# A change to a kernel

A Trainium2 kernel in raw Bass. Each change is traced through the code before it is run; then its result is given, and at the end why.

## The inputs

From the reference program:

~~~python
D_MODEL = 1024
BATCH = 1
SEQ = 256
DEPTH = 2
DEC_BATCH = 8
DEC_SEQ = 8
PAST_LEN = 2048
PAGE_SIZE = 128
D_MIX = D_MODEL
D_A = D_MIX // 2
N_A = 64
H_A = D_A // N_A
D_B = D_MIX - D_A
H_B = 4
DK_B = D_B // H_B
R_W = 64
R_A = 64
R_G = 128
RWKV_COLS = 3 * D_A + R_W + R_A + R_G
MLSTM_COLS = 4 * D_B + 2 * H_B
IN_COLS = RWKV_COLS + MLSTM_COLS
RWKV_SPLITS = [D_A, 2 * D_A, 3 * D_A, 3 * D_A + R_W, 3 * D_A + R_W + R_A]
MLSTM_SPLITS = [2 * D_B, 3 * D_B, 4 * D_B, 4 * D_B + H_B]
CONV_W = 4
CHUNK = 64
D_FF = 2816
ALPHA = (2.0 * DEPTH) ** 0.25
BETA = (8.0 * DEPTH) ** -0.25
LN_EPS = 1e-5
GN_EPS = 64e-5
MH_EPS = 1e-6
kernel_name = 'hymba_rwkv7_mlstm_macaron_deepnorm_step'
~~~

The reference program's inputs, by name, type and shape:

~~~text
x_prompt: float32 [1, 256, 1024]
x_sample: float32 [8, 8, 1024]
state_shift: float32 [2, 8, 1792]
state_wkv: float32 [2, 8, 8, 64, 64]
state_conv: float32 [2, 8, 3, 1024]
state_C: float32 [2, 8, 4, 128, 128]
state_n: float32 [2, 8, 4, 128]
state_m: float32 [2, 8, 4]
ffn1_wg: float32 [2, 1024, 2816]
ffn1_wu: float32 [2, 1024, 2816]
ffn1_wd: float32 [2, 2816, 1024]
ln1_g: float32 [2, 1024]
ln1_b: float32 [2, 1024]
w_in: float32 [2, 1024, 3848]
mu_shift: float32 [2, 1792]
w0: float32 [2, 512]
w2: float32 [2, 64, 512]
a0: float32 [2, 512]
a2: float32 [2, 64, 512]
g2: float32 [2, 128, 512]
k_k: float32 [2, 512]
k_a: float32 [2, 512]
r_k: float32 [2, 8, 64]
gn_g: float32 [2, 512]
gn_b: float32 [2, 512]
conv_w: float32 [2, 4, 1024]
conv_b: float32 [2, 1024]
i_bias: float32 [2, 4]
f_bias: float32 [2, 4]
mh_g: float32 [2, 512]
w_out: float32 [2, 1024, 1024]
ln2_g: float32 [2, 1024]
ln2_b: float32 [2, 1024]
ffn2_wg: float32 [2, 1024, 2816]
ffn2_wu: float32 [2, 1024, 2816]
ffn2_wd: float32 [2, 2816, 1024]
ln3_g: float32 [2, 1024]
ln3_b: float32 [2, 1024]
~~~

## The kernel

This version passes the check below. Parts that the changes do not touch are left out, as marked.

~~~python
import math
from contextlib import ExitStack
import concourse.bass as bass
from concourse import mybir
ALU = mybir.AluOpType
ACT = mybir.ActivationFunctionType
F32 = mybir.dt.float32
F32R = mybir.dt.float32r
AX_X = mybir.AxisListType.X
P = 128
NEG = -1e30
E_HALF = math.exp(-0.5)
class Signal:
    def __init__(self, sem, n, head=0):
        self.sem, self.n, self.head = sem, n, head
    def by(self, L, k):
        return L * self.n + (self.head + k)
def hymba_kernel(nc, I, O):
# ... lines 19 to 22 left out
    T = TP + TS
# ... lines 24 to 32 left out
    KT = DM // P
# ... lines 34 to 58 left out
    LOOK = 3
# ... lines 60 to 66 left out
    with ExitStack() as ctx:
        def sb(name, shape, dt=F32):
            return ctx.enter_context(nc.sbuf_tensor(name, shape, dt))
# ... lines 70 to 75 left out
        ring = sb("ring", [P, 2 * RS * KT * P])
# ... lines 77 to 80 left out
        with ExitStack() as split:
            xh = split.enter_context(nc.sbuf_tensor("xh", [P, KT, T], F32R))
            xl = split.enter_context(nc.sbuf_tensor("xl", [P, KT, T], F32R))
# ... lines 84 to 100 left out
        early = gbias[0:1, 3:4]
# ... lines 102 to 116 left out
        scratch = sb("scratch", [P, SCW])
# ... lines 118 to 126 left out
        FB = 16000 + RCOLS + 2 * DB
        silu = area(FB, 2, T)
        hval = area(FB + 2 * T, 2, T)
        sq = area(FB + 4 * T, KT, T)
# ... lines 131 to 222 left out
        bank = [ctx.enter_context(nc.psum_tensor(f"bank{i}", [P, 512], F32)) for i in range(8)]
# ... lines 224 to 230 left out
        x_turned = signal("x_turned", 0, KT)
        x0_ready = signal("x0_ready", 0, KT)
        x0_hi = signal("x0_hi", 0, KT)
        x0_low = signal("x0_low", 0, KT)
# ... lines 235 to 251 left out
        vrows_in = signal("vrows_in", 16 * 17)
# ... lines 253 to 803 left out
        def rwkv_tile_previous(act, L, t):
            n = RT[t]
            act.wait_ge(used.sem, used.by(L, WI + t + 1))
            if t == 0:
                act.wait_ge(vec_ready.sem, vec_ready.by(L, 1))
            b, mu = bank[t % RS], vec[:, V_MU + n:V_MU + n + 1]
            act.activation(tails[:, :, n], b[:, TP - 1:T:ST], ACT.Copy)
            act.activation(rm[:, n, 1:TP], b[:, 0:TP - 1], ACT.Identity, scale=mu)
            act.activation(seqs(rm[:, n, TP:T])[:, :, 1:ST], seqs(b[:, TP:T])[:, :, 0:ST - 1], ACT.Identity,
                           scale=mu).then_inc(prev_ready.sem, 1)
        def mlstm_tile_out(act, L, t):
            kind, n = MT[t - NRW]
            act.wait_ge(used.sem, used.by(L, WI + t + 1))
            b = bank[t % RS]
            if kind == "v":
                last = act.activation(mv[:, n, :], b[:, 0:T], ACT.Copy)
            elif kind == "o":
                last = act.activation(og[:, n, :], b[:, 0:T], ACT.Copy)
            else:
                act.activation(pq[n][:, LEAD:S0C], b[:, 0:TP], ACT.Copy)
                act.activation(hist(pq[n])[:, :, LEAD:SEG], seqs(b[:, TP:T]), ACT.Copy)
                last = act.activation(ends[:, :, :, n], b[:, TP - ST:T].rearrange("p (s t) -> p s t", t=ST)[
                    :, :, ST - LEAD:ST], ACT.Copy)
            last.then_inc(out_ready.sem, 1)
        def silu_of(act, L, n):
            act.wait_ge(conv_ready.sem, conv_ready.by(L, n + 1))
            c = cq[n % NCQ]
            act.activation(qk[:, n, 0:TP], c[:, 0:TP], ACT.Silu)
            act.activation(seqs(qk[:, n, TP:T]), hist(c)[:, :, 0:ST], ACT.Silu).then_inc(qk_ready.sem, 1)
        def lora_out(act, L, pair):
            act.wait_ge(lora_mm.sem, lora_mm.by(L, pair + 1))
            for i in range(2):
                j = 2 * pair + i
                act.activation(lw[:, j, :], bank[4 + i][:, 0:T], ACT.Sigmoid, bias=vec[:, V_W0 + j:V_W0 + j + 1])
                last = act.activation(aa[:, j, :], bank[6 + i][:, 0:T], ACT.Sigmoid,
                                      bias=vec[:, V_A0 + j:V_A0 + j + 1])
            last.then_inc(lora_ready.sem, 1)
        def scaled_keys(act, L):
            act.wait_ge(shift_ready.sem, shift_ready.by(L, 2 + NJ))
            for j in range(NJ):
                act.activation(kk[:, j, :], rm[:, NJ + j, :], ACT.Identity, scale=vec[:, V_KK + j:V_KK + j + 1])
            act.drain()
            act.activation(kksq[:, :, :], kk[:, :, :], ACT.Square).then_inc(kk_sq.sem, 1)
        def copy_gate(act, L):
            act.wait_ge(lora_mm.sem, lora_mm.by(L, 3))
            for j in range(NJ):
# ... lines 850 to 855 stand in the diff
            act.activation(e1[:, :, :], cum[:, :, :], ACT.Exp, scale=-E_HALF).then_inc(exp_ready.sem, 1)
        def logarithms(act, L):
            act.drain()
            act.activation(row[:, 2, :], row[:, 2, :], ACT.Ln, bias=ones[0:HB, 0:1]).then_inc(lnf_ready.sem, 1)
            act.wait_ge(kk_norm2.sem, kk_norm2.by(L, 1))
            act.activation(kksq[:, :, :], kksq[:, :, :], ACT.Ln)
            act.drain()
            act.activation(kksq[:, :, :], kksq[:, :, :], ACT.Exp, scale=-0.5).then_inc(kk_norm.sem, 1)
        def second_exponents(act, L):
            act.wait_ge(cumx_ready.sem, cumx_ready.by(L, 1))
            act.activation(e2[:, :, :], e2[:, :, :], ACT.Exp, scale=-E_HALF).then_inc(exp_ready.sem, 1)
            act.activation(lw[:, :, :], cum[:, :, :], ACT.Exp, scale=E_HALF).then_inc(exp_ready.sem, 1)
        def copy_gate_columns(act, L):
            act.wait_ge(cols_turned.sem, cols_turned.by(L, 1))
            act.activation(n0[:, :, :], bank[4][:, 64:64 + SB * HB].rearrange("p (b h) -> p b h", b=SB), ACT.Copy)
            for n in range(NTT):
                rows = TT[n][1]
                src = bank[4][0:rows, n * 3 * HB:(n + 1) * 3 * HB].rearrange("p (q h) -> p q h", q=3)
                act.activation(cols[0:rows, n, 0, :], src[:, 0, :], ACT.Copy)
                last = act.activation(cols[0:rows, n, 1:3, :], src[:, 1:3, :], ACT.Exp)
            last.then_inc(cols_ready.sem, 1)
        def copy_keys(act, L, n):
            rows = TT[n][1]
            act.wait_ge(kv_turned.sem, kv_turned.by(L, n + 1))
            for h in range(HB):
                last = act.activation(kt[0:rows, n, h, :], bank[4 + n][0:rows, h * DK:(h + 1) * DK], ACT.Identity,
                                      scale=cols[0:rows, n, 2, h:h + 1])
            last.then_inc(kv_ready.sem, 1)
        def copy_values(act, L, n):
            rows = TT[n][1]
            act.wait_ge(kv_turned.sem, kv_turned.by(L, NTT + n + 1))
            act.activation(va[0:rows, n, :, 0:DK], bank[(7, 4, 5)[n]][0:rows, :].rearrange("p (h d) -> p h d", h=HB),
                           ACT.Copy).then_inc(kv_ready.sem, 1)
        def output_gate(act, L):
            act.activation(og[:, :, :], og[:, :, :], ACT.Sigmoid)
            act.drain()
            for h in range(HB):
                last = act.activation(og[:, h, :], og[:, h, :], ACT.Identity, scale=vec[:, V_MH + h:V_MH + h + 1])
            last.then_inc(og_ready.sem, 1)
        def tile_weights(act, L, n):
            rows = TT[n][1]
            act.wait_ge(tile_mm.sem, tile_mm.by(L, n + 1))
            if n:
                act.activation(rexp[:, 0:HB * rows], bank[5][:, 0:HB * rows], ACT.Exp)
            act.wait_ge(wlog_ready.sem, wlog_ready.by(L, n + 1))
            act.activation(wexp[0:rows, :, 0:rows], wexp[0:rows, :, 0:rows], ACT.Exp).then_inc(wexp_ready.sem, 1)
        def copy_nums(act, L, n):
            rows = TT[n][1]
            act.wait_ge(num_mm.sem, num_mm.by(L, n + 1))
            act.activation(num[0:rows, n, 0:3, :], bank[4][0:rows, 0:3 * (DK + 1)].rearrange("p (h d) -> p h d", h=3),
                           ACT.Copy)
            act.activation(num[0:rows, n, 3, :], bank[5][0:rows, 0:DK + 1], ACT.Copy).then_inc(num_ready.sem, 1)
# ... lines 908 to 913 left out
        def copy_side(act, L, k):
            act.wait_ge(side_mm.sem, side_mm.by(L, k + 1))
            b = bank[7]
            if k < VALUES:
                last = act.activation(tail[:, :], b[0:(SB + 1) * NRW, 0:P], ACT.Copy)
            elif k < KEYS:
                for q in range(2):
                    rows = PART[1 - q]
                    last = act.activation(uv[rows, k - VALUES, :, q, :], heads4(b)[rows], ACT.Copy)
            elif k < RVS:
                c, q = (k - KEYS) // 2, (k - KEYS) % 2
                last = act.activation(bkt[c][:, :, q, :], heads4(b), ACT.Copy)
            elif k < ENDS:
                chunks_ = RV[k - RVS]
                last = act.activation(yr[:, slot(chunks_[0]):slot(chunks_[-1]) + 1, :, :].rearrange(
                    "p c j v -> p (c j v)"), b[:, 0:len(chunks_) * NJ * NA], ACT.Copy)
            elif k < MEMS:
                for i, (s0_, s1_) in enumerate(END_ROWS):
                    rows = slice(0, (s1_ - s0_) * END_BLOCK)
                    last = act.activation(ctail[rows, i, :], b[rows, i * P:(i + 1) * P], ACT.Copy)
            else:
                i = k - MEMS
                last = act.activation(s0[:, 2 * i:2 * i + 2, :, :].rearrange("p b j v -> p (b j v)"), b[:, :],
                                      ACT.Copy)
            last.then_inc(side_copied.sem, 1)
        def copy_growth(act, L, n):
            lv, c = LEVELS[n]
            act.wait_ge(x_mm.sem, x_mm.by(L, n + 1))
            for q in range(2):
                rows = slice(0, P) if lv < NLV[c] - 1 else PART[1 - q]
                last = act.activation(xx[rows, c, q, :, :].rearrange("p j s -> p (j s)"),
                                      bank[growth_bank(n) + q][rows, 0:NJ * CH], ACT.Copy)
# ... lines 946 to 957 left out
        def copy_memory(act, L, i):
            j = MEMORIES[i]
            act.wait_ge(ss_mm.sem, ss_mm.by(L, i + 2))
            act.activation(wkv_out[:, :, j, :], bank[4 + j][:, :].rearrange("p (b k) -> p b k", b=SB),
                           ACT.Copy).then_inc(sw_ready.sem, 1)
        def scalar_recurrence(act, L, split_hi):
            for c in range(NPC):
                if c == 2:
                    act.wait_ge(samples_mm.sem, samples_mm.by(L, 1))
                    act.activation(s0sum[:, :, :, :].rearrange("p j s t -> p (j s t)"), bank[3][:, :],
                                   ACT.Copy).then_inc(s0sum_ready.sem, 1)
                if c == 3:
                    act.wait_ge(samples_mm.sem, samples_mm.by(L, 3))
                    act.activation(uv[PART[1], NPC, :, 1, :], heads4(bank[3])[PART[1]],
                                   ACT.Copy).then_inc(us_ready.sem, 1)
                act.wait_ge(u_mm.sem, u_mm.by(L, c + 1))
                act.activation(uv[PART[1], c, :, 1, :], heads4(bank[1])[PART[1]], ACT.Copy).then_inc(u_ready.sem, 1)
                if c == 3:
                    act.wait_ge(samples_mm.sem, samples_mm.by(L, 4))
                    act.activation(yr[:, slot(NPC), :, :], heads4(bank[3]), ACT.Copy).then_inc(ys_ready.sem, 1)
# ... lines 978 to 980 left out
                act.activation(yr[:, slot(c), :, :], heads4(bank[2]), ACT.Copy).then_inc(y_ready.sem, 1)
                if c == 1:
                    act.wait_ge(left_done.sem, left_done.by(L, NLEFT))
                    act.activation(xh[:, NJ:KT, :], og[:, :, :], ACT.Copy).then_inc(yb_hi.sem, 1)
            deviations(act, L, 3)
            act.wait_ge(ss_mm.sem, ss_mm.by(L, 1))
            act.activation(pwkv_out[:, :, :], heads4(bank[1]), ACT.Copy).then_inc(sw_ready.sem, 1)
# ... lines 988 to 992 left out
            for n in range(LOOK):
                split_hi(WO + n)
# ... lines 995 to 997 left out
            for j in range(NJ):
                act.wait_ge(ya_ready.sem, ya_ready.by(L, j + 1))
                act.activation(xh[:, j, :], ya[:, j, :], ACT.Copy).then_inc(ya_hi.sem, 1)
                if j == 0:
                    copy_memory(act, L, 3)
        def scalar_mixers(act, L, split_hi):
# ... lines 1004 to 1021 left out
            scalar_recurrence(act, L, split_hi)
# ... lines 1023 to 1058 left out
        def gate_sums(dve, L):
            tt, stt, ts = dve.tensor_tensor, dve.scalar_tensor_tensor, dve.tensor_scalar
            dve.wait_ge(lnf_ready.sem, lnf_ready.by(L, 1))
            stt(out=row[:, 1, :], in0=row[:, 1, :], scalar=0.0, in1=row[:, 2, :], op0=ALU.min, op1=ALU.subtract)
# ... lines 1063 to 1065 left out
            tt(row[:, 0, :], row[:, 0, :], row[:, 3, :], ALU.subtract)
# ... lines 1067 to 1083 left out
            tt(seqs(row[:, 6, TP:T]), per_seq(lim[:, 8:8 + SB]), seqs(m_[:, TP:T]), ALU.subtract)
            stt(out=row[:, 1, :], in0=b_, scalar=-1.0, in1=m_, op0=ALU.mult, op1=ALU.subtract)
            for at in (0, P):
                ts(row[:, 2, at:at + P], g_[:, at:at + P], m_[:, at + P - 1:at + P], LOG_KSCALE, ALU.subtract, ALU.add)
            stt(out=seqs(row[:, 2, TP:T]), in0=seqs(g_[:, TP:T]), scalar=LOG_KSCALE,
                in1=per_seq(m_[:, TP + ST - 1:T:ST]), op0=ALU.add, op1=ALU.subtract).then_inc(rows_ready.sem, 1)
# ... lines 1090 to 1117 left out
        def exclusive_sums(dve, L):
            dve.wait_ge(rk_mm.sem, rk_mm.by(L, 1))
            dve.tensor_tensor(e2[:, :, :], cum[:, :, :], lw[:, :, :], ALU.subtract).then_inc(cumx_ready.sem, 1)
# ... lines 1121 to 1219 left out
        def head_means(dve, L, g):
# ... lines 1221 to 1235 left out
            tt(heads[:, :, 0:DK], heads[:, :, 0:DK], wide(stat(1)), ALU.subtract)
# ... lines 1237 to 1287 left out
        def mix_lo(dve, L, j):
# ... lines 1289 to 1291 left out
            dve.tensor_tensor(xl[:, j, :], ya[:, j, :], xh[:, j, :].bitcast(F32), ALU.subtract).then_inc(
# ... lines 1293 to 1310 left out
        def vector_recurrence(dve, L, split_lo):
# ... lines 1312 to 1361 left out
            tt(xl[:, NJ:KT, :], og[:, :, :], xh[:, NJ:KT, :].bitcast(F32), ALU.subtract).then_inc(yb_split.sem, 1)
            for n in range(LOOK):
                split_lo(WO + n)
# ... lines 1365 to 1377 left out
        def vector_mixers(dve, L, split_lo):
# ... lines 1379 to 1416 left out
            vector_recurrence(dve, L, split_lo)
# ... lines 1418 to 1747 left out
        def _(pe):
            pe.wait_ge(ident_ready.sem, 1)
            for n, (at, rows) in enumerate(TT):
                pe.wait_ge(rows_in[n].sem, 16)
                for k in range(KT):
                    mm = pe.transpose(bank[k][:, at:at + rows], xrows[0:rows, n, k * P:(k + 1) * P],
                                      ident[0:rows, 0:rows])
                    if n == NTT - 1:
                        mm.then_inc(x_turned.sem, 1)
            for L in range(DEPTH):
                def chunk_of_columns(p, i, out):
                    pe.wait_ge(lo_ready.sem, lo_ready.by(L, RS * i + p + 1))
                    for k in range(KT):
                        last = three_passes(pe, out, slot_of(L, p), k * P, xh[:, k, :], xl[:, k, :], k == 0, k == KT - 1)
                    last.then_inc(used.sem, 1)
                def early_chunk(p, out):
                    pe.wait_ge(lo_ready.sem, p + 1)
                    for k in range(KT):
                        pe.wait_ge(x0_low.sem, k + 1)
                        last = three_passes(pe, out, slot_of(L, p), k * P, xh[:, k, :], xl[:, k, :], k == 0,
                                            k == KT - 1)
                    last.then_inc(used.sem, 1)
                def first_chunks(base, which, outs):
# ... lines 1771 to 1773 left out
                    for k in range(KT + 1):
                        if k < KT:
                            pe.wait_ge(xh_ready.sem, xh_ready.by(L, before + k + 1))
                            for n in range(LOOK):
                                slot = slot_of(L, base + n)
                                for w in (whi, wlo):
                                    pe.matmul(outs[n], w[:, slot, k * P:(k + 1) * P], xh[:, k, :],
                                              start=(k == 0 and w is whi), stop=False)
                        if k:
                            pe.wait_ge(x_ready.sem, x_ready.by(L, before + k))
                            for n in range(LOOK):
                                last = pe.matmul(outs[n], whi[:, slot_of(L, base + n), (k - 1) * P:k * P],
                                                 xl[:, k - 1, :], start=False, stop=(k == KT))
                                if k == KT:
                                    last.then_inc(used.sem, 1)
                def raw_chunks(base, f):
# ... lines 1790 to 1796 left out
                    for k in range(KT + 1):
                        if k == 4:
# ... lines 1799 to 1802 left out
                            for o in range(GROUP[which], KT):
                                pe.matmul(RAW_SUMS[0][:, 0:T], means[:, :], z[:, o, :], start=False, stop=(o == KT - 1))
                                pe.wait_ge(sq_ready.sem, sq_ready.by(L, before + o + 1))
                                mm = pe.matmul(RAW_SUMS[1][:, 0:T], means[:, :], sq[:, o, :], start=False,
# ... lines 1807 to 1828 left out
                def first_mixes():
# ... lines 1830 to 1834 left out
                    for k in order:
                        if k < NJ:
                            pe.wait_ge(ya_split.sem, ya_split.by(L, k + 1))
                        for n in range(LOOK):
                            last = three_passes(pe, bank[WO_BANKS[n]][:, 0:T], slot_of(L, WO + n), k * P, xh[:, k, :],
                                                xl[:, k, :], k == order[0], k == order[-1])
# ... lines 1841 to 1846 left out
                def ln_sums(which):
                    sums = LN_SUMS[which]
                    for o in range(GROUP[which], KT):
# ... lines 1850 to 1852 left out
                        mm = pe.matmul(sums[1][:, 0:T], means[:, :], sq[:, o, :], start=False, stop=(o == KT - 1))
# ... lines 1854 to 1967 left out
                    if p - WO >= 4:
                        pe.wait_ge(z_ready.sem, z_ready.by(L, KT + p - WO - 3))
                    chunk_of_columns(p, 0, bank[WO_BANKS[(p - WO) % 4]][:, 0:T])
                ffn(U2, 1, 2)
            def turned(n, half):
                for k in range(4):
                    last = pe.transpose(bank[END_BANKS[n, half]][:, k * P:(k + 1) * P],
                                        z[:, 4 * half + k, END_AT[n]:END_AT[n] + P], ident[:, :])
                last.then_inc(end_turned.sem, 1)
            pe.wait_ge(z_ready.sem, ALL_Z - KT + 4)
            turned(*END_TURNS[0])
            turned(*END_TURNS[1])
            pe.wait_ge(group_ready.sem, DEPTH * 3)
            pe.wait_ge(z_ready.sem, ALL_Z)
            pe.wait_ge(sq_ready.sem, ALL_Z)
            for q, parts in enumerate(((zsum, z[:, KT - 2, :], z[:, KT - 1, :]), (sqsum, sq[:, KT - 2, :], sq[:, KT - 1, :]))):
                for n in range(NTT):
                    for i, src in enumerate(parts):
                        last = pe.matmul(bank[7][:, 2 * n + q:2 * n + q + 1], src[:, END_AT[n]:END_AT[n] + P],
                                         means[:, 0:1], start=(i == 0), stop=(i == 2))
            last.then_inc(stats_ready.sem, 1)
            for n, half in END_TURNS[2:]:
                turned(n, half)
        @block.scalar
        def _(act):
            act.wait_ge(ident_ready.sem, 1)
            act.activation(early, ident[0:1, 0:1], ACT.Copy)
            for L in range(DEPTH):
                def split_hi(p, i=0):
                    slot = slot_of(L, p)
                    act.wait_ge(raw_in[slot].sem, 16 * (i + (L * NPOS + p) // RS + 1))
                    if L or p >= RS:
                        act.wait_ge(used.sem, used.by(L, RS * i + p - RS + 1))
                    act.activation(whi[:, slot, :], raw[:, slot, :], ACT.Copy).then_inc(hi_ready.sem, 1)
                def squares(first, last, which):
                    for o in range(first, last):
                        act.wait_ge(z_ready.sem, z_ready.by(L, which * KT + o + 1))
                        act.activation(sq[:, o, :], z[:, o, :], ACT.Square).then_inc(sq_ready.sem, 1)
                def gain_and_bias_hi(which):
                    act.activation(rhi[:, :, T:T + 2], gain_and_bias(which), ACT.Copy).then_inc(gb_hi.sem, 1)
                def raw_hi(first, last, which):
                    g0 = V_LN + which * 2 * KT
                    for o in range(first, last):
                        act.wait_ge(z_ready.sem, z_ready.by(L, which * KT + o + 1))
# ... lines 2012 to 2018 stand in the diff
                    act.activation(rstd, var, ACT.Ln)
                    act.drain()
                    act.activation(rstd, rstd, ACT.Exp, scale=-0.5).then_inc(rstd_ready.sem, 1)
                def layer_norm(which):
                    root_of_variance(which, rstd)
                    g0 = V_LN + which * 2 * KT
                    last_norm = L == DEPTH - 1 and which == 2
                    for o in range(KT):
                        act.wait_ge(norm_ready.sem, norm_ready.by(L, which * KT + o + 1))
                        if not last_norm:
                            act.activation(xh[:, o, :], z[:, o, :], ACT.Identity,
                                           bias=vec[:, g0 + KT + o:g0 + KT + o + 1]).then_inc(xh_ready.sem, 1)
                    for o in range(KT):
                        act.activation(x[:, o, :], z[:, o, :], ACT.Identity,
                                       bias=vec[:, g0 + KT + o:g0 + KT + o + 1]).then_inc(xf_ready.sem, 1)
                def ffn(base, f, which, follow):
                    def up(p, i):
                        split_hi(p + LOOK, i)
                        d = p - base
                        if d % 2:
                            pair = (RS // 2) * i + d // 2
                            act.wait_ge(used.sem, used.by(L, RS * i + p))
                            act.wait_ge(up_done.sem, up_done.by(L, f * NFF + pair - 1))
                            act.activation(silu[:, (d // 2) % 2, :], bank[(d - 1) % RS][:, 0:T], ACT.Silu).then_inc(
                                silu_ready.sem, 1)
                    def up_raw(p, i):
                        r = RAW[L, f]
                        d = p - base
                        if d:
                            split_hi(p + LOOK, i)
                        if d % 2:
                            pair = (RS // 2) * i + d // 2
                            act.wait_ge(scaled_ready.sem, r * NFF + pair + 1)
                            act.wait_ge(up_done.sem, up_done.by(L, f * NFF + pair - 1))
                            act.activation(silu[:, (d // 2) % 2, :], scaled_g[:, 0:T], ACT.Silu,
                                           bias=scaled_g[:, T + 1:T + 2]).then_inc(silu_ready.sem, 1)
                    def normed(o):
                        g0 = V_LN + (2 * f - 1) % 3 * 2 * KT
                        act.wait_ge(norm_ready.sem, norm_ready.by(L, (2 * f - 1) * KT + o + 1))
                        act.activation(x[:, o, :], z[:, o, :], ACT.Identity, bias=vec[:, g0 + KT + o:g0 + KT + o + 1],
                                       scale=vec[:, g0 + o:g0 + o + 1]).then_inc(xf_ready.sem, 1)
                    def vectors():
                        act.wait_ge(vec_turned.sem, vec_turned.by(L, 1))
                        act.activation(vec[:, :], bank[0][:, 0:NV1 + NV2], ACT.Copy).then_inc(vec_ready.sem, 1)
                    raw_next = (L, f) == (0, 1)
                    if (L, f) in RAW:
                        for p in range(base, base + RS):
                            up_raw(p, 0)
                        each(act, base + RS, NUP - RS, up_raw)
                        act.wait_ge(used.sem, used.by(L, base + NUP))
                        for n in range(NDN):
                            split_hi(base + NUP + LOOK + n)
                            if n < 4:
                                normed(2 * n)
                                normed(2 * n + 1)
                            if n == 4 and f == 0:
                                act.drain()
                                vectors()
                    else:
                        for p in range(base, base + RS):
                            up(p, 0)
                        each(act, base + RS, NUP - RS, up)
                        vectors()
                        each(act, base + NUP + LOOK, NDN, split_hi)
                    if raw_next:
                        gain_and_bias_hi(which)
                    squares(0, 4, which)
                    if raw_next:
                        raw_hi(0, 4, which)
                    for n in range(LOOK, NDN):
                        split_hi(base + NUP + NDN + n)
                        if n == NDN - 2:
                            if L == DEPTH - 1 and which == 2:
                                act.activation(early, ones[0:1, 0:1], ACT.Sqrt)
                            squares(4, 6, which)
                            if raw_next:
                                raw_hi(4, 6, which)
                    for p in follow:
                        split_hi(p)
                    squares(6, KT, which)
                    if raw_next:
                        raw_hi(6, KT, which)
                        split_hi(NPOS + LOOK)
                        root_of_variance(which, root[:, 0:T])
# ... lines 2103 to 2113 stand in the diff
                    if t + LOOK < NIN:
                        split_hi(WI + t + LOOK)
                    if t == 23:
                        silu_of(act, L, 0)
                        silu_of(act, L, 1)
                    if t > 23:
                        silu_of(act, L, t - 22)
                    if t == 3:
                        act.wait_ge(gates_mm.sem, gates_mm.by(L, 1))
                        act.activation(gate_parts, bank[4][:, 0:T], ACT.Copy).then_inc(gates_copied.sem, 1)
                    if t < NRW:
                        rwkv_tile_previous(act, L, t)
                    else:
                        mlstm_tile_out(act, L, t)
                    if t == 2:
                        act.wait_ge(shift_ready.sem, shift_ready.by(L, 2))
                        act.activation(rm[:, 3 * NJ + 1, :], rm[:, 3 * NJ + 1, :], ACT.Sigmoid)
                        act.activation(rm[0:RW, 3 * NJ, :], rm[0:RW, 3 * NJ, :], ACT.Tanh).then_inc(lora_act.sem, 1)
                    if t == 6:
                        lora_out(act, L, 0)
                    if t == 8:
                        lora_out(act, L, 1)
                    if t == 8:
                        scaled_keys(act, L)
                    if t == 10:
                        copy_gate(act, L)
                    if t == 10:
                        first_exponents(act, L)
                    if t == 14:
                        logarithms(act, L)
                    if t == 17:
                        second_exponents(act, L)
                    if t == 24:
                        copy_gate_columns(act, L)
                scalar_mixers(act, L, split_hi)
                split_hi(WO + LOOK)
                gain_and_bias_hi(1)
                for p in range(KT):
                    split_hi(WO + LOOK + 1 + p)
                    squares(p, p + 1, 1)
                    raw_hi(p, p + 1, 1)
                root_of_variance(1, root[:, 0:T])
                ffn(U2, 1, 2, range(NPOS, NPOS + LOOK) if L + 1 < DEPTH else [])
            act.wait_ge(var_ready.sem, DEPTH * 3)
            act.activation(token_sd, token_var, ACT.Sqrt).then_inc(rstd_ready.sem, 1)
            act.wait_ge(tokens_ready.sem, 1)
            for n, half in END_TILES:
                act.wait_ge(end_turned.sem, END_TURNS.index((n, half)) + 1)
                act.activation(end_rows(n, half), bank[END_BANKS[n, half]][:, :], ACT.Identity,
                               bias=token_shift[:, n:n + 1], scale=token_root[:, n:n + 1]).then_inc(end_normed.sem, 1)
        @block.vector
# ... lines 2165 to 2173 stand in the diff
                    dve.wait_ge(hi_ready.sem, hi_ready.by(L, RS * i + p + 1))
                    dve.tensor_tensor(wlo[:, slot, :], raw[:, slot, :], whi[:, slot, :].bitcast(F32),
                                      ALU.subtract).then_inc(lo_ready.sem, 1)
                def residual(first, last, which, c, b0, done):
                    dve.wait_ge(xf_ready.sem, xf_ready.by(L, which * KT))
                    for o in range(first, last):
                        dve.wait_ge(used.sem, used.by(L, done(o)))
                        dve.scalar_tensor_tensor(out=z[:, o, :], in0=bank[b0 + (o - first) % 4][:, 0:T], scalar=c,
                                                 in1=x[:, o, :], op0=ALU.mult, op1=ALU.add).then_inc(
                            z_ready.sem, 1)
                def variance(which, rstd):
                    eps = LN_EPS / ALPHA ** 2
                    sums = [b[:, 0:T] for b in sums_of(L, which)]
                    dve.wait_ge(msq_ready.sem, msq_ready.by(L, which + 1))
                    dve.scalar_tensor_tensor(out=var, in0=sums[1], scalar=eps, in1=rstd,
                                             op0=ALU.add, op1=ALU.subtract)
                    dve.drain()
                    dve.tensor_scalar(var, var, eps, None, ALU.max).then_inc(var_ready.sem, 1)
                    return sums
                def gain_and_bias_lo(which, r):
                    dve.wait_ge(gb_hi.sem, r + 1)
                    dve.tensor_tensor(rlo[:, :, T:T + 2], gain_and_bias(which), rhi[:, :, T:T + 2].bitcast(F32),
                                      ALU.subtract).then_inc(gb_lo.sem, 1)
                def raw_lo(first, last, which):
                    g0 = V_LN + which * 2 * KT
                    for o in range(first, last):
                        dve.wait_ge(xh_ready.sem, xh_ready.by(L, which * KT + o + 1))
                        dve.scalar_tensor_tensor(out=rlo[:, o, 0:T], in0=z[:, o, :], scalar=vec[:, g0 + o:g0 + o + 1],
                                                 in1=rhi[:, o, 0:T].bitcast(F32), op0=ALU.mult,
                                                 op1=ALU.subtract).then_inc(x_ready.sem, 1)
                def mean_of_root(which):
                    sums = variance(which, root[:, 0:T])
                    dve.tensor_copy(root[:, T:T + 2], ones[:, 0:2])
                    dve.wait_ge(rstd_ready.sem, rstd_ready.by(L, which + 1))
                    dve.scalar_tensor_tensor(out=mean, in0=sums[0], scalar=-1.0, in1=root[:, 0:T], op0=ALU.mult,
                                             op1=ALU.mult)
                    dve.drain()
                def layer_norm(which):
                    sums = variance(which, rstd)
                    dve.tensor_copy(mean, sums[0])
                    dve.drain()
                    for o in range(0, KT - 2, 2):
                        dve.tensor_tensor(z[:, o:o + 2, :], z[:, o:o + 2, :],
                                          bcast(mean.rearrange("p (k t) -> p k t", k=1), 1, 2), ALU.subtract)
# ... lines 2218 to 2221 left out
                    def low(o):
                        dve.wait_ge(xh_ready.sem, xh_ready.by(L, which * KT + o + 1))
                        dve.scalar_tensor_tensor(out=xl[:, o, :], in0=z[:, o, :],
                                                 scalar=vec[:, g0 + KT + o:g0 + KT + o + 1],
                                                 in1=xh[:, o, :].bitcast(F32), op0=ALU.add,
                                                 op1=ALU.subtract).then_inc(x_ready.sem, 1)
                    for o in range(KT):
                        dve.scalar_tensor_tensor(out=z[:, o, :], in0=z[:, o, :], scalar=vec[:, g0 + o:g0 + o + 1],
                                                 in1=rstd, op0=ALU.mult, op1=ALU.mult).then_inc(norm_ready.sem, 1)
                        if o + 6 < KT:
                            dve.tensor_tensor(z[:, o + 6, :], z[:, o + 6, :], mean, ALU.subtract)
# ... lines 2233 to 2237 left out
                def ffn(base, f, which, follow):
                    def up(p, i):
                        split_lo(p + LOOK, i)
# ... lines 2241 to 2253 left out
                    def up_raw(p, i):
                        r = RAW[L, f]
                        if p > base:
                            split_lo(p + LOOK, i)
# ... lines 2258 to 2278 left out
                                  hh[:, bass.ds(k, 1), :].rearrange("p k t -> p (k t)"))
                            dve.scalar_tensor_tensor(out=hi, in0=scaled[:, 0:T], scalar=scaled[:, T + 1:T + 2],
                                                     in1=silu[:, s, :], op0=ALU.add, op1=ALU.mult)
                            dve.scalar_tensor_tensor(out=hval[:, s, :], in0=scaled[:, 0:T], scalar=scaled[:, T + 1:T + 2],
                                                     in1=silu[:, s, :], op0=ALU.add, op1=ALU.mult).then_inc(
                                up_done.sem, 1)
                    def normed(o):
                        spread = lambda t: bcast(t.rearrange("p (k t) -> p k t", k=1), 1, 2)
                        dve.tensor_tensor(z[:, o:o + 2, :], z[:, o:o + 2, :], spread(root[:, 0:T]), ALU.mult)
                        dve.drain()
                        dve.tensor_tensor(z[:, o:o + 2, :], z[:, o:o + 2, :], spread(mean), ALU.add).then_inc(
                            norm_ready.sem, 2)
                    raw_next = (L, f) == (0, 1)
                    c = 0.5 / ALPHA
                    if (L, f) in RAW:
                        for p in range(base, base + RS):
                            up_raw(p, 0)
                        each(dve, base + RS, NUP - RS, up_raw)
                        for n in range(NDN):
                            split_lo(base + NUP + LOOK + n)
                            if n < 4:
                                normed(2 * n)
                    else:
                        for p in range(base, base + RS):
                            up(p, 0)
                        each(dve, base + RS, NUP - RS, up)
                        each(dve, base + NUP + LOOK, NDN, split_lo)
                    residual(0, 4, which, c, 4, lambda o: base + NUP + NDN)
                    if raw_next:
                        gain_and_bias_lo(which, 1)
                        raw_lo(0, 4, which)
                    for n in range(LOOK, NDN):
                        if n == NDN - 2:
                            residual(4, 6, which, c, 0, lambda o: base + NUP + NDN + NPAIR + 1)
                        split_lo(base + NUP + NDN + n)
                        if n == NDN - 2 and raw_next:
                            raw_lo(4, 6, which)
                    for p in follow:
                        split_lo(p)
                    residual(6, KT, which, c, 2, lambda o: base + FFN)
                    if raw_next:
                        raw_lo(6, KT, which)
                        split_lo(NPOS + LOOK)
                        mean_of_root(which)
# ... lines 2323 to 2330 stand in the diff
                    if t + LOOK < NIN:
                        split_lo(WI + t + LOOK)
                    if t < NRW:
                        rwkv_tile_mixed(dve, L, t)
                    if t == 4:
                        gate_rows(dve, L)
                    if t == 7:
                        decay_sums(dve, L, 0)
                    if t == 9:
                        decay_sums(dve, L, 1)
                    if t == 9:
                        gated_keys(dve, L)
                    if t == 11:
                        key_queries(dve, L)
                    if t == 13:
                        floor_of_norms(dve, L)
                    if t == 14:
                        decayed_queries(dve, L)
                    if t == 15:
                        gate_sums(dve, L)
                    if t == 16:
                        exclusive_sums(dve, L)
                    if t == 17:
                        unit_keys(dve, L)
                    if t == 18:
                        decayed_keys(dve, L, 0)
                        conv_leads(dve, L)
                    if t == 19:
                        decayed_keys(dve, L, 1)
                    if t == 20:
                        bonus_terms(dve, L)
                    if 20 <= t < 20 + NQK:
                        conv(dve, L, t - 20)
                vector_mixers(dve, L, split_lo)
                def mixed(p):
                    residual(p, p + 1, 1, 1.0 / ALPHA, WO_BANKS[p % 4], lambda o: WO + o + 1)
                split_lo(WO + LOOK)
                gain_and_bias_lo(1, RAW[L, 1])
                for p in range(KT):
                    mixed(p)
                    split_lo(WO + LOOK + 1 + p)
                    raw_lo(p, p + 1, 1)
                mean_of_root(1)
                ffn(U2, 1, 2, range(NPOS, NPOS + LOOK) if L + 1 < DEPTH else [])
            dve.wait_ge(stats_ready.sem, DEPTH * 3)
            dve.tensor_copy(token_sums, bank[7][:, 0:2 * NTT])
            dve.drain()
            token_mean, token_power = token_sums[:, 0:2 * NTT:2], token_sums[:, 1:2 * NTT:2]
            dve.tensor_tensor(token_square, token_mean, token_mean, ALU.mult)
            dve.drain()
            dve.scalar_tensor_tensor(out=token_var, in0=token_power, scalar=LN_EPS / ALPHA ** 2, in1=token_square,
                                     op0=ALU.add, op1=ALU.subtract)
            dve.drain()
            dve.tensor_scalar(token_var, token_var, LN_EPS / ALPHA ** 2, None, ALU.max).then_inc(var_ready.sem, 1)
            dve.wait_ge(rstd_ready.sem, DEPTH * 3)
            dve.reciprocal(token_root, token_sd)
            dve.drain()
            dve.scalar_tensor_tensor(out=token_shift, in0=token_mean, scalar=-1.0, in1=token_root, op0=ALU.mult,
                                     op1=ALU.mult).then_inc(tokens_ready.sem, 1)
            dve.wait_ge(last_rows_in.sem, 32)
            for c, (n, half) in enumerate(END_TILES):
                dve.wait_ge(end_normed.sem, c + 1)
                cols_ = slice(half * 4 * P, (half + 1) * 4 * P)
                mm = dve.tensor_tensor(end_rows(n, half), end_rows(n, half), last_rows[:, 0, cols_], ALU.mult)
                if c < BY_POOL:
                    mm.then_inc(end_scaled.sem, 1)
                else:
                    dve.drain()
                    dve.tensor_tensor(end_rows(n, half), end_rows(n, half), last_rows[:, 1, cols_], ALU.add).then_inc(
                        end_done.sem, 1)
# ... lines 2401 to 2410 stand in the diff
                    def one(k, i):
                        pair = f * NFF + k + 2 * i
                        pool.wait_ge(up_done.sem, up_done.by(L, pair + 1))
                        at = lambda t: (t[:, bass.ds(k + 2 * i, 1), :].rearrange("p k t -> p (k t)"))
                        pool.tensor_tensor(at(hl), hval[:, k % 2, :], at(hh).bitcast(F32), ALU.subtract).then_inc(
                            hl_done.sem, 1)
                    with pool.Fori(0, NFF // 2) as i:
                        one(0, i)
                        one(1, i)
                def group_sums(which):
                    for o in range(1, GROUP[which]):
                        for done, out, src in ((z_ready, zsum, z), (sq_ready, sqsum, sq)):
                            if o > 1:
                                pool.drain()
                            pool.wait_ge(done.sem, done.by(L, which * KT + o + 1))
                            last = pool.tensor_tensor(out, src[:, 0, :] if o == 1 else out, src[:, o, :], ALU.add)
                    last.then_inc(group_ready.sem, 1)
                hidden_lo(0)
                load_small_weights(pool, L)
                if L == 0:
                    make_constants(pool)
                group_sums(0)
                pool.wait_ge(xf_ready.sem, xf_ready.by(L, KT))
                pool_mixers(pool, L)
                group_sums(1)
                hidden_lo(1)
                group_sums(2)
            for c, (n, half) in enumerate(END_TILES[:BY_POOL]):
                pool.wait_ge(end_scaled.sem, c + 1)
                pool.tensor_tensor(end_rows(n, half), end_rows(n, half),
                                   last_rows[:, 1, half * 4 * P:(half + 1) * 4 * P], ALU.add).then_inc(end_shifted.sem, 1)
_INS = ["x_prompt", "x_sample", "state_shift", "state_wkv", "state_conv", "state_C", "state_n", "state_m",
        "ffn1_wg", "ffn1_wu", "ffn1_wd", "ln1_g", "ln1_b", "w_in", "mu_shift", "w0", "w2", "a0", "a2", "g2", "k_k",
        "k_a", "r_k", "gn_g", "gn_b", "conv_w", "conv_b", "i_bias", "f_bias", "mh_g", "w_out", "ln2_g", "ln2_b",
        "ffn2_wg", "ffn2_wu", "ffn2_wd", "ln3_g", "ln3_b"]
_OUTS = [("y_prompt", "x_prompt"), ("y_sample", "x_sample"), ("p_shift", "state_shift"), ("p_wkv", "state_wkv"),
         ("p_conv", "state_conv"), ("p_C", "state_C"), ("p_n", "state_n"), ("p_m", "state_m"),
         ("s_shift", "state_shift"), ("s_wkv", "state_wkv"), ("s_conv", "state_conv"), ("s_C", "state_C"),
         ("s_n", "state_n"), ("s_m", "state_m")]
def kernel(**inputs):
    import numpy as _np
    import concourse.bacc as _bacc
    from concourse.bass_utils import run_bass_kernel_spmd as _run
    nc = _bacc.Bacc("TRN2", target_bir_lowering=False, num_devices=1)
# ... lines 2455 to 2467 left out
~~~

## The check

Each version is built for the chip and then run in the instruction-level simulator with its race detector on. The run must end, and the outputs must be finite and agree with the reference within bounds. A version can fail by a data race, a semaphore race, a deadlock, NaN or inf, wrong values, a read of memory that it has not written, or a refusal by the build. The simulator fills memory that was never written with NaN and refuses most reads of bytes that still belong to an earlier tile. The race detector takes semaphore waits and drains, with what follows from them, as order. Queue order serves between TensorE's matmuls and transposes, except in the row-tile case below; on another engine it does not order a compute instruction's write after an earlier compute instruction's read, whatever the distance. It also counts as data races, when nothing orders them, two engines on one PSUM bank and 32-partition quadrant, reads included; two matmuls from different row tiles of one tiling mode into one bank and quadrant; and two Pool instructions in which different Q7 cores both read or both write the same 16 partitions, the cores being counted from each operand's start partition. A wait on an engine's compute instruction covers its earlier compute instructions. Most reads of SBUF or PSUM bytes last written under another tensor's name are refused, padding included.

## Change 1, to the kernel above

~~~diff
--- before.py
+++ after.py
@@ -850,6 +850,7 @@
                 last = act.activation(gg[:, j, :], bank[4 + j][:, 0:T], ACT.Copy)
             last.then_inc(lora_ready.sem, 1)
         def first_exponents(act, L):
+            act.preload_act_table_set("natural_log_exp_and_others")
             act.wait_ge(absf_ready.sem, absf_ready.by(L, 1))
             act.activation(row[:, 2, :], row[:, 2, :], ACT.Exp, scale=-1.0)
             act.wait_ge(cum_ready.sem, cum_ready.by(L, 1))
@@ -2012,7 +2013,7 @@
                         act.activation(rhi[:, o, 0:T], z[:, o, :], ACT.Identity,
                                        scale=vec[:, g0 + o:g0 + o + 1]).then_inc(xh_ready.sem, 1)
                 def root_of_variance(which, rstd):
-                    act.activation(early, sq[0:1, 0, 0:1], ACT.Ln)
+                    act.preload_act_table_set("natural_log_exp_and_others")
                     act.wait_ge(stats_ready.sem, stats_ready.by(L, which + 1))
                     act.activation(rstd, sums_of(L, which)[0][:, 0:T], ACT.Square).then_inc(msq_ready.sem, 1)
                     act.wait_ge(var_ready.sem, var_ready.by(L, which + 1))
@@ -2103,11 +2104,13 @@
                     elif which == 0:
                         layer_norm(which)
                 if L == 0:
+                    split_hi(0)
                     for k in range(KT):
-                        act.wait_ge(x0_ready.sem, k + 1)
-                        act.activation(xh[:, k, :], x[:, k, :], ACT.Copy).then_inc(x0_hi.sem, 1)
-                        if k in (3, 6):
-                            split_hi(k // 3 - 1)
+                        act.wait_ge(x_turned.sem, k + 1)
+                        act.activation(xh[:, k, :], bank[k][:, 0:T], ACT.Copy).then_inc(x0_hi.sem, 1)
+                        act.activation(x[:, k, :], bank[k][:, 0:T], ACT.Copy).then_inc(x0_ready.sem, 1)
+                        if k == 3:
+                            split_hi(1)
                     split_hi(2)
                 ffn(U1, 0, 0, range(WI, WI + LOOK))
                 for t in range(NIN):
@@ -2165,9 +2168,6 @@
         def _(dve):
             dve.nop().then_inc(up_done.sem, 2)
             dve.nop().then_inc(hl_done.sem, 2)
-            for k in range(KT):
-                dve.wait_ge(x_turned.sem, k + 1)
-                dve.tensor_copy(x[:, k, :], bank[k][:, 0:T]).then_inc(x0_ready.sem, 1)
             for L in range(DEPTH):
                 def split_lo(p, i=0):
                     slot = slot_of(L, p)
@@ -2323,8 +2323,15 @@
                     elif which == 0:
                         layer_norm(which)
                 if L == 0:
-                    for p in range(LOOK):
-                        split_lo(p)
+                    split_lo(0)
+                    for k in range(KT):
+                        dve.wait_ge(x0_hi.sem, k + 1)
+                        dve.wait_ge(x0_ready.sem, k + 1)
+                        dve.tensor_tensor(xl[:, k, :], bank[k][:, 0:T], xh[:, k, :].bitcast(F32),
+                                          ALU.subtract).then_inc(x0_low.sem, 1)
+                        if k == 3:
+                            split_lo(1)
+                    split_lo(2)
                 ffn(U1, 0, 0, range(WI, WI + LOOK))
                 presets(dve, L)
                 for t in range(NIN):
@@ -2401,10 +2408,7 @@
         @block.gpsimd
         def _(pool):
             make_identity(pool)
-            for k in range(KT):
-                pool.wait_ge(x0_hi.sem, k + 1)
-                pool.tensor_tensor(xl[:, k, :], x[:, k, :], xh[:, k, :].bitcast(F32), ALU.subtract).then_inc(
-                    x0_low.sem, 1)
+            pool.wait_ge(x_turned.sem, KT)
             for L in range(DEPTH):
                 start_layer(pool, L)
                 def hidden_lo(f):
~~~

### Trace

1. Hunks, in order.
- `first_exponents`: adds a table preload ahead of its wait.
- `root_of_variance`: the dummy `Ln` that read `sq[0:1,0,0:1]` and wrote `early` becomes the same preload.
- ScalarE, L == 0: `split_hi(0)` moves ahead of the loop. Each trip waits on `x_turned`, then writes `xh[:,k,:]` (`x0_hi`) and `x[:,k,:]` (`x0_ready`) from `bank[k]`. `split_hi(1)` follows k = 3.
- VectorE prologue: the eight `bank[k]` to `x` copies go.
- VectorE, L == 0: `split_lo(0)`, then eight subtractions `bank[k] - xh` into `xl` (`x0_low`), with `split_lo(1)` after k = 3 and `split_lo(2)` at the end.
- GpSimd: its eight subtractions go and `wait_ge(x_turned.sem, KT)` replaces them.

2. Preload. The Trainium skill's ScalarE page lists `natural_log_exp_and_others` as a set that holds both exp and ln. `first_exponents` and `logarithms` use Exp and Ln, and `root_of_variance` uses Square, Ln and Exp. If Square were missing from the set, could the result be garbage? That page says a pass of the compiler back end puts a load before every activation that needs one, so an early preload affects time rather than the function evaluated. It touches no tensor. How the builder treats the method cannot be read from the printed lines.

3. The removed write of `early`. Does anything use its value? The printed uses are writes only: the initial `Copy` at kernel start and the final `Sqrt` from `ones`. The removed line also read `sq` element 0, and dropping a read adds no hazard. `Square` still waits on `stats_ready`, so the sums are complete before it reads PSUM.

4. ScalarE against TensorE at the start. The transposes run n outermost, k innermost, and only n = NTT-1 carries `mm.then_inc(x_turned.sem, 1)`. Value 1 means `bank[0]` is complete; value 4 means banks 0 to 3; value 8 means all. The skill states that matmuls complete in program order, so the earlier n writes are covered. At k = 0 ScalarE reads bank 0 while TensorE may write bank 1: different banks. At k = 7 it waits for 8. Reading one bank twice on ScalarE is no conflict.

5. ScalarE against VectorE on one bank. Both now read `bank[k]`, and reads against reads collide in one bank and quadrant. VectorE has `dve.wait_ge(x0_hi.sem, k + 1)` and `dve.wait_ge(x0_ready.sem, k + 1)`. For k = 0, `x0_ready` = 1 comes from ScalarE's second read of bank 0, so both reads are over. ScalarE's next reads are of bank 1. For k = 3 VectorE reads bank 3 after value 4 and ScalarE is in `split_hi(1)` or further on, past bank 3. For k = 7 value 8 means ScalarE is through with bank 7. Had only `x0_hi` been waited on, the `x` copy would overlap; the second wait closes it.

6. Bank reuse by TensorE. `early_chunk` waits `x0_low >= k + 1` before each k. Value k + 1 now follows VectorE's read of `bank[k]`, which follows both ScalarE reads. In the old code the same value followed GpSimd's subtraction, then `x0_hi`, then `x0_ready`, thus VectorE's copy of `bank[k]`. Is any bank released sooner than before? No: each `x0_low` value implies that all readers of banks 0..k have finished, the same guarantee. Which bank each early chunk writes stands in omitted lines, yet after its k = 0 step a first chunk into bank 0 meets finished readers, and chunk 1 starts after value 8.

7. Data for the first matmuls. `xl[:,k,:]` is ordered by `x0_low`. `xh[:,k,:]` is ordered through VectorE's wait on `x0_hi`. The subtraction has one PSUM input and one SBUF input, float32 views of width T, all starting at partition 0, with an SBUF output. The VectorE page permits that, and the PSUM page's limit of one PSUM tensor input is kept. Values match: the bank holds what `x` held, so `bank - xh` is the former low part.

8. `x` has a new writer. `residual` on VectorE reads `x[:,o,:]`. Formerly VectorE wrote it; now ScalarE does. VectorE has waited for `x0_ready` 1 to 8 before `ffn`, so every write is complete. Later ScalarE writes of `x` in `layer_norm` follow `norm_ready`, which VectorE raises after its residual reads. Later ScalarE writes of `xh` follow the same signal, after VectorE's early reads of `xh`.

9. Possible cycle. ScalarE: `split_hi(0)` needs `raw_in[slot]` at 16, with no `used` wait since L = 0 and p < RS. VectorE: `split_lo(0)` needs `hi_ready` 1, already given. After its k = 3 it needs `hi_ready` 2, which ScalarE gives after its own k = 3, with no wait on VectorE. The last needs 3, given by `split_hi(2)`. TensorE needs `lo_ready` 1, 2, 3, in that order. ScalarE in this block waits only on TensorE transposes and weight loads. The transposes need `ident_ready` and the row loads. The issuing lines for `raw` are omitted; nothing printed ties them to the x signals.

10. Increment counts. `x0_hi`, `x0_ready` and `x0_low` still receive eight each, each from one engine; `x_turned` still receives eight. `up_done` and `hl_done` nops stay. No wait can be met by two sources.

11. GpSimd's lost ordering. It used to know that ScalarE had done `xh` 7 and everything earlier, including the initial `early` write into `gbias`. Now it knows that the transposes are complete, and so that `xrows` and `ident` have been read. Can `start_layer` write something ScalarE or VectorE still uses? Its body is omitted. Small weights are loaded after `hidden_lo(0)`, whose wait on `up_done` from real FFN work comes after all of the block. If `start_layer` reuses the `xrows` bytes, `x_turned` at 8 covers the TensorE reads. No printed line shows a conflict.

12. VectorE neighbours. `split_lo(1)` writes `wlo`, and the subtractions write separate `xl` slices: no overlap. Each `xl` slice's later rewrite by `low` waits for `xh_ready`, after TensorE and `residual` progress.

13. Weighing. The riskiest new access is VectorE's read of `bank[k]` just after ScalarE's two reads; the `x0_ready` wait orders it. What remains uncertain is the builder's handling of the preload and the body of `start_layer`. The printed orders all hold, so the expected result is a correct run.

Verdict before the run: it passes the check (chance of passing: 83 in 100).

### Result

The version passed the check. It also gave the right result on a Trainium2 chip.

## Why change 1 passed

A near version failed with a data race:

~~~text
RaceCondition: Single-core race (core 0)
WRITE(scratch) without proper synchronization with prior op WRITE(scratch) that updates rows_in0 to 16, but this WRITE only waited on rows_in0 >= 0. Both are SDMA packets (numbered per (queue, engine) ring, over the whole run, in the order their producers registered them): prior is packets on HWDGE queue of SP (qSPDynamicHW) engines 0,1,2,3,4,5,6,7,8,9,10,11,12,13,14,15 (#0 on engine 0); current is packets on SWDGE queue 0 (qPoolDynamic) engines 0,1,2,3,4,5,6,7,8,9,10,11,12,13 (#0 on engine 0): different DMA queues, and nothing but a waited semaphore orders packets across queues. Remedy: wait  [cut]
[cut]
~~~

From that version to this one:

~~~diff
--- before.py
+++ after.py
@@ -2409,4 +2409,5 @@
         def _(pool):
             make_identity(pool)
+            pool.wait_ge(x_turned.sem, KT)
             for L in range(DEPTH):
                 start_layer(pool, L)
~~~

The weakest place is GpSimd's start. Change 1 removes its eight subtractions, and with them the wait on `x0_hi`. In the kernel before change 1 that wait led back through `x0_ready` and `x_turned` to the transposes, each of which follows `pe.wait_ge(rows_in[n].sem, 16)`. That chain kept GpSimd's first DMAs behind the loads of the input rows.

The new `pool.wait_ge(x_turned.sem, KT)` restores it directly. Only the transposes of the last `n` increment `x_turned`, and TensorE has waited for every `rows_in[n]` before them. At KT = 8 the row loads have landed and the transposes that read them are complete.

The near version lacks only this line. Its message names two writes of `scratch`: an SP-queue DMA that brings `rows_in0` to 16, and a `qPoolDynamic` DMA that had waited on `rows_in0 >= 0`. The later DMA is likely one issued in `start_layer`, whose body is left out.

The rule comes from the message and the DMA skill page: different queues order nothing, and only a waited semaphore does. The passing race check shows that a wait reached through TensorE counts. What the near version would do on a chip is not run.

The trace in hindsight. Step 11 decided it: it asked what GpSimd lost and answered that "`x_turned` at 8 covers the TensorE reads" if `start_layer` reuses the `xrows` bytes. The recorded pair is write against write, which the same wait closes through `rows_in`; step 11 did not say so, and step 13 ranked VectorE's read of `bank[k]` as riskiest instead. Steps 2, 6, 9 and 11 leaned on what is not printed: builder handling of the preload, the early chunks' banks, the raw loads and `start_layer`. The pass settles these doubts for the check, and the chip run gave the right result.

To carry over. When an engine's compute block is removed, list what its waits also ordered for the DMAs which that engine issues next, including writes into bytes that another queue's load filled, and check that a remaining wait reaches that load's completion.
